# A change to a kernel

A Trainium2 kernel in raw Bass for eight cores. Each change is traced through the code before it is run; then its result is given, and at the end why.

## The inputs

From the reference program:

~~~python
D_MODEL = 1024
BATCH = 1
SEQ = 1024
DEPTH = 1
N_MEM = 256
MLSTM_HEADS = 4
MLSTM_HEAD_DIM = D_MODEL // 8
SB_HEADS = 4
SB_HEAD_DIM = D_MODEL // 16
MEM_HEADS = 4
MEM_HEAD_DIM = D_MODEL // 16
D_MLSTM = MLSTM_HEADS * MLSTM_HEAD_DIM
D_SB = SB_HEADS * SB_HEAD_DIM
D_MEMX = MEM_HEADS * MEM_HEAD_DIM
D_MIX = D_MLSTM + D_SB + D_MEMX
CONV_WIDTH = 4
CHUNK = 128
Q_BLOCK = 128
EPS = 1e-6
SPLIT_SIZES = (D_MLSTM,) * 5 + (MLSTM_HEADS, MLSTM_HEADS) + (D_SB,) * 4 + (D_MEMX,) * 2
D_IN = sum(SPLIT_SIZES)
kernel_name = "hybrid_mlstm_stickbreak_memxattn_layer"
_drawn_inputs = setup_inputs
def setup_inputs(seed: int = 0) -> dict:
    key = jax.random.key(seed)
    ks = jax.random.split(key, 16)
    f32 = jnp.float32
    nrm = lambda k, s: jax.random.normal(k, s, f32)
    return {
        "x": nrm(ks[0], (BATCH, SEQ, D_MODEL)),
        "mem": nrm(ks[1], (BATCH, N_MEM, D_MODEL)),
        "g_pre": 1.0 + 0.05 * nrm(ks[2], (D_MODEL,)),
        "w_in": nrm(ks[3], (D_MODEL, D_IN)) * D_MODEL ** -0.5,
        "conv_w": nrm(ks[4], (CONV_WIDTH, 2 * D_MLSTM)) * CONV_WIDTH ** -0.5,
        "conv_b": 0.01 * nrm(ks[5], (2 * D_MLSTM,)),
        "i_bias": 0.1 * nrm(ks[6], (MLSTM_HEADS,)),
        "f_bias": jnp.linspace(3.0, 6.0, MLSTM_HEADS, dtype=f32) + 0.1 * nrm(ks[7], (MLSTM_HEADS,)),
        "g_mlstm_head": 1.0 + 0.05 * nrm(ks[8], (D_MLSTM,)),
        "g_sb_head": 1.0 + 0.05 * nrm(ks[9], (D_SB,)),
        "g_mem_head": 1.0 + 0.05 * nrm(ks[10], (D_MEMX,)),
        "g_mem": 1.0 + 0.05 * nrm(ks[11], (D_MODEL,)),
        "w_mem_kv": nrm(ks[12], (D_MODEL, 2 * D_MEMX)) * D_MODEL ** -0.5,
        "w_out": nrm(ks[13], (D_MIX, D_MODEL)) * D_MIX ** -0.5,
        "g_post": 1.0 + 0.05 * nrm(ks[14], (D_MODEL,)),
    }
def setup_inputs(seed=0):
    import zlib
    import numpy as np
    out = dict(_drawn_inputs(seed))
    spreads = {}
    factors = {'conv_b': 21.575,
     'i_bias': 200.0,
     'g_mlstm_head': 15.199,
     'g_sb_head': 4.649,
     'g_mem_head': 4.639,
     'g_mem': 3.259}
    for name, (base, spread) in spreads.items():
        noise = np.random.default_rng([zlib.crc32(name.encode()), seed]).standard_normal(out[name].shape)
        drawn = base * np.exp(spread * noise) if base else spread * noise
        out[name] = __import__('jax').numpy.asarray(drawn.astype(out[name].dtype))
    for name, factor in factors.items():
        out[name] = (out[name] * factor).astype(out[name].dtype)
    return out
~~~

## The kernel

This version passes the check below. Parts that the changes do not touch are left out, as marked.

~~~python
from contextlib import ExitStack
import concourse.bass as bass
from concourse import mybir
ALU = mybir.AluOpType
ACT = mybir.ActivationFunctionType
AX_X = mybir.AxisListType.X
F32 = mybir.dt.float32
F32R = mybir.dt.float32r
BF16 = mybir.dt.bfloat16
NCORES = 8
P = 128
S = 1024
D = 1024
KT = D // P
NT = S // P
OWN = NT - 1
PRIOR = S - P
HALF = 512
NM = 256
H = 4
DH = 128
DA = 64
CW = 4
VW = DH + 1
HALO = 4
NQ = P + HALO
EPS = 1e-6
NEG = -1e30
C_QM, C_KM, C_VM, C_OM, C_ZM, C_IF = 0, 512, 1024, 1536, 2048, 2560
C_QS, C_KS, C_VS, C_ZS, C_QC, C_ZC = 2568, 2824, 3080, 3336, 3592, 3848
PT_CW, PT_CB, PT_GPRE, PT_GMEM, PT_GHEAD, N_PT = 0, 32, 40, 48, 56, 64
PW = 256
# ... lines 33 to 40 stand in the diff
             "z_m0": C_ZM, "z_m1": C_ZM + PW}
IN_PANELS = list(PANEL_COL)
# ... lines 43 to 53 stand in the diff
BANK |= {"q_sc": 0, "k_m00": 2, "k_m01": 3, "k_m10": 0, "k_m11": 1, "q_m0": 2, "q_m1": 3}
V_ORDER = [OWN] + list(range(OWN))
BANK |= {f"v_m0_{t}": n % 4 for n, t in enumerate(V_ORDER)}
BANK |= {"q_m2": 0, "q_m3": 1, "k_m20": 2, "k_m21": 3, "z_sc": 0, "k_m30": 2, "k_m31": 3}
BANK |= {f"v_m1_{t}": (1, 0, 2, 3)[n] for n, t in enumerate(V_ORDER[:4])}
BANK |= {"oz0": 1}
BANK |= {f"v_m1_{t}": (0, 2, 3)[n % 3] for n, t in enumerate(V_ORDER[4:])}
BANK |= {"oz1": 1, "out_b": 3, "out_a": 2}
GROUPS = list(BANK)
G = {name: n for n, name in enumerate(GROUPS)}
WARM_UP = 10
LOW = 2 * KT
WEIGHTS_STAY = [(0, i, k) for k in range(KT) for i in range(2)] + [(1, 0, k) for k in range(KT)]
WEIGHTS_MOVE = [(i, 0, k) for k in range(KT) for i in range(2)] + [(0, 1, k) for k in range(KT)]
PASSES = ((0, 0), (1, 0), (0, 1))
CONV = [("k", 0), ("k", 1), ("q", 0), ("q", 1), ("q", 2), ("q", 3), ("k", 2), ("k", 3)]
ROUNDS = [(0, 1), (2, 3), (4, 5), (6,)]
def hybrid_block(nc, x, x_t, gate_in, mem, mem_t, params, w_in, w_vs, w_mem, w_out, g_post, out):
    with ExitStack() as ctx:
        def sem(name):
# ... lines 74 to 109 left out
        panel_at("T", r_t, "wt")
        panel_at("K", r_kst, "wk")
        def home_of(name):
            return "VS" if name == "v_s" else HOME[name]
# ... lines 114 to 125 left out
        mt = place(again(r_kst), "mt", [P, 2, KT, NM], F32R)
        m_raw = place(again(r_kst, KT * NM * 4), "m_raw", [P, KT, NM])
        k_stack = place(again(r_kst), "k_stack", [P, H, S], F32R)
        xr_03 = place(again(r_t), "xr_03", [P, 4, D])
# ... lines 130 to 132 left out
        xr_45 = place(again(r_k), "xr_45", [P, 2, D])
# ... lines 134 to 139 left out
        xr_67 = place(again(r_v[0]), "xr_67", [P, 2, D])
        mraw = place(again(r_v[1]), "mraw", [P, 2, D])
        v_s = place(again(r_v[1]), "v_s", [P, NT, H * DA])
# ... lines 143 to 145 left out
        x_own, gpost = place(q, "x_own", [P, D]), place(q, "gpost", [P, D])
        rs_bc = place(again(r_bc), "rs_bc", [P, S])
        result = place(again(r_bc), "result", [P, D])
# ... lines 149 to 154 left out
        k_c = place(r_c, "k_c", [P, 2, NM])
# ... lines 156 to 167 left out
        rm_bc = place(q, "rm_bc", [P, NM])
# ... lines 169 to 175 left out
        gates = place(r_c, "gates", [P, D])
        r_gate["end"] = r_c["at"]
        q = again(r_gate)
        q_c = place(q, "q_c", [P, 2, P])
# ... lines 180 to 212 left out
        sso = place(r_c, "sso", [P, 2])
        rso = place(r_c, "rso", [P, 1])
        ps = ctx.enter_context(nc.psum_tensor("ps", [P, 8 * HALF], F32))
        def bank(b, n=HALF, off=0, parts=P):
            return ps[0:parts, b * HALF + off:b * HALF + off + n]
# ... lines 218 to 222 left out
        s_raw = {home: sem(f"s_raw_{home}") for home in ("S0", "S1", "S2", "T", "K", "H0", "H1", "H2")}
# ... lines 224 to 226 left out
        sq_act, sq_dve, means_ready, factors_ready, bc_done, bc_ready = (sem(n) for n in (
            "sq_act", "sq_dve", "means_ready", "factors_ready", "bc_done", "bc_ready"))
        norms_ready = sem("norms_ready")
        kc_copied, ks_copied, kc_scaled, ks_scaled, ks_high, ks_lowed = (sem(n) for n in (
            "kc_copied", "ks_copied", "kc_scaled", "ks_scaled", "ks_high", "ks_lowed"))
# ... lines 232 to 234 left out
        pj_done = sem("pj_done")
# ... lines 236 to 254 left out
        out_squared, res_ready = sem("out_squared"), sem("res_ready")
# ... lines 256 to 263 left out
        def release_of(name):
            return bank_free[BANK[name]], sum(BANK[n] == BANK[name] for n in GROUPS[:G[name] + 1])
# ... lines 266 to 280 left out
        def _(sp):
# ... lines 282 to 284 left out
            def panel(name, after=()):
                assert name == PANELS[len(fetched)], name
                before = [n for n in fetched if HOME[n] == HOME[name]]
                fetched.append(name)
                if before and before[-1] in LAST_USE:
                    sp.wait_ge(pj_done, G[LAST_USE[before[-1]]] + 1)
                src = (w_mem[("mem_k", "mem_v").index(name)] if name in ("mem_k", "mem_v") else w_vs if name == "v_s"
                       else w_out[int(name[3])] if name[:3] == "out" else w_in[IN_PANELS.index(name)])
                sp.dma_start(w_raw(name), src).then_inc(s_raw[HOME[name]], 16)
            for n in range(KT // 2):
                ks = slice(2 * n, 2 * n + 2)
                sp.dma_start(w_raw("k_s")[:, ks, :], w_in[IN_PANELS.index("k_s")][:, ks, :]).then_inc(s_ks[n], 16)
                sp.dma_start(x_raw[:, ks, 0:HALF], x_t[0][:, ks, :]).then_inc(s_xt[n], 16)
                if n == 0:
                    sp.dma_start(pt[:, :], params).then_inc(s_par, 16)
            fetched.append("k_s")
            for n in range(KT // 2):
                ks = slice(2 * n, 2 * n + 2)
                sp.dma_start(x_raw[:, ks, HALF:S], x_t[1][:, ks, :]).then_inc(s_xt[KT // 2 + n], 16)
            panel("mem_k")
# ... lines 305 to 312 stand in the diff
            panel("k_m0")
            panel("q_s")
            sp.wait_ge(sq_act, 2)
            sp.wait_ge(sq_dve, 2)
            panel("q_c")
            for h in range(H):
                sp.wait_ge(ks_lowed, h + 1)
                sp.dma_start(head_part(k_stack, h + 1)[:, h, :].bitcast(F32),
                             head_part(ks_low, h)[:, h // 2, :].bitcast(F32)).then_inc(ks_moved[h], 16)
            panel("v_m0")
            panel("q_m0")
            panel("k_m1")
            panel("q_m1")
# ... lines 326 to 334 stand in the diff
            sp.wait_ge(kv_done, len(ROUNDS))
            sp.wait_ge(n_done, 1)
            sp.dma_start(x_own[:, :], x[PRIOR:S, :]).then_inc(s_end, 16)
            sp.dma_start(gpost[:, :], bass.AP(g_post.tensor, 0, [[0, P], [1, D]])).then_inc(s_end, 16)
            panel("out2")
            panel("out3")
            sp.wait_ge(pj_done, G["v_m1_1"] + 1)
            panel("out0")
            sp.wait_ge(pj_done, G["v_m1_3"] + 1)
            panel("out1")
            for half in range(2):
                sp.wait_ge(res_ready, half + 1)
                cs = slice(HALF * half, HALF * half + HALF)
                sp.dma_start(out[:, cs], result[:, cs]).then_inc(s_result, 16)
            sp.wait_ge(s_result, 32)
        @block.gpsimd
        def _(pool):
            chain = Chain(pool, self_pool)
            chain(pool.memset(ident[:, :], 0.0))
            pool.affine_select(out=ident[:, :], in_=ident[:, :], compare_op=ALU.not_equal, fill=1.0, base=0,
# ... lines 355 to 368 left out
            pool.affine_select(out=maskb[:, :], in_=maskb[:, :], compare_op=ALU.is_gt, fill=NEG, base=0,
                               pattern=[[-1, P]], channel_multiplier=1)
            pool.affine_select(out=maskd[:, :], in_=maskd[:, :], compare_op=ALU.is_ge, fill=NEG, base=0,
                               pattern=[[1, P]], channel_multiplier=-1).then_inc(consts_ready, 1)
            lowered = []
            def low(name):
                assert name == LOW_POOL[len(lowered)], name
                lowered.append(name)
                pool.wait_ge(w_hi, HI_ORDER.index(name) + 1)
                raw, hi, lo = w_raw(name), w_part(name, 0), w_part(name, 1)
                for k in range(0, KT, PIECE):
                    ks = slice(k, k + PIECE)
                    ins = pool.tensor_tensor(lo[:, ks, :], raw[:, ks, :], hi[:, ks, :].bitcast(F32), ALU.subtract)
                ins.then_inc(w_lo, 1)
            low("v_s")
            low("k_m0")
            pool.wait_ge(bc_ready, 1)
            pool.wait_ge(ks_copied, 4)
            for m in range(2):
                for n in range(2):
# ... lines 389 to 410 stand in the diff
            low("out2")
            low("out0")
            low("out1")
        @block.tensor
        def _(pe):
            htp, mtp = (ht[:, 0], ht[:, 1]), (mt[:, 0], mt[:, 1])
            def wait_high(name):
                pe.wait_ge(w_hi, HI_ORDER.index(name) + 1)
            def wait_low(name):
                if name in LOW_DVE:
                    pe.wait_ge(w_lo_dve, LOW_DVE.index(name) + 1)
                else:
                    pe.wait_ge(w_lo, LOW_POOL.index(name) + 1)
            def open_group(name):
                before = [n for n in GROUPS[:G[name]] if BANK[n] == BANK[name]]
                if before:
                    pe.wait_ge(*release_of(before[-1]))
                return BANK[name]
            def product(dst, stat, move, passes, panel, first=0, end=3 * KT):
                for n in range(first, end):
# ... lines 431 to 437 left out
            def features(name, panel, a, tok, first=0, end=3 * KT, src=htp):
                if first == 0:
                    open_group(name)
                last = product(bank(BANK[name], tok.stop - tok.start),
                               lambda i, k: w_part(panel, i)[:, k, P * a:P * a + P],
                               lambda j, k: src[j][:, k, tok], WEIGHTS_STAY, panel, first, end)
                if end == 3 * KT:
                    last.then_inc(pj_done, 1)
                return last
            def tokens(name, panels, t, src=htp):
                open_group(name)
                for a, panel in enumerate(panels):
                    n = VSW if panel == "v_s" else PW
                    last = product(bank(BANK[name], n, PW * a), lambda i, k: src[i][:, k, P * t:P * t + P],
                                   lambda j, k: w_part(panel, j)[:, k, 0:n], WEIGHTS_MOVE, panel)
                last.then_inc(pj_done, 1)
            def token_part(name, panel, t, part):
                if part == 0:
                    open_group(name)
                last = product(bank(BANK[name], PW), lambda i, k: htp[i][:, k, P * t:P * t + P],
                               lambda j, k: w_part(panel, j)[:, k, :], WEIGHTS_MOVE, panel, KT * part, KT * part + KT)
                if part == 2:
                    last.then_inc(pj_done, 1)
# ... lines 461 to 466 left out
                for n in range(KT // 2):
                    if half == 0:
                        pe.wait_ge(ks_hi, n + 1)
                    for k in (2 * n, 2 * n + 1):
                        pe.wait_ge(lo_done, KT * half + k + 1)
                        for a in range(2):
                            features(f"k_s{half}{a}", "k_s", a, tok, 2 * k, 2 * k + 2)
                    if n:
                        if half == 0:
                            pe.wait_ge(ks_lo, n)
                        for a in range(2):
                            features(f"k_s{half}{a}", "k_s", a, tok, LOW + 2 * n - 2, LOW + 2 * n)
                if half == 0:
                    pe.wait_ge(ks_lo, KT // 2)
                for a in range(2):
                    features(f"k_s{half}{a}", "k_s", a, tok, LOW + KT - 2)
            pe.wait_ge(m_lo, KT)
            for n in range(2):
                features(f"mem_k{n}", "mem_k", n, slice(0, NM), src=mtp)
            for t in range(2):
# ... lines 487 to 493 stand in the diff
                                         ident[:, :], start=True, stop=True)
                    last.then_inc(bc_done, 1)
            tokens("q_sc", ("q_s", "q_c"), OWN)
            def gate_sums():
                pe.wait_ge(lf_ready, 1)
                pe.wait_ge(consts_ready, 1)
                pe.matmul(bank(7, OWN * H, H), tri[:, 0, :], lf[:, 0:OWN, :], start=True, stop=False,
                          skip_group_check=True)
                pe.matmul(bank(7, OWN * H), ones[:, :], lf_behind[:, :, :], start=False, stop=False,
                          skip_group_check=True)
                pe.matmul(bank(7, H, NT * H), tri[:, 1, :], lf[:, OWN, :], start=False, stop=True,
                          skip_group_check=True).then_inc(sums_done, 1)
            def key_part(a, half, part):
                features(f"k_m{a}{half}", f"k_m{a // 2}", a % 2, slice(HALF * half, HALF * half + HALF), KT * part,
                         KT * part + KT)
            def queries_turned():
                pe.wait_ge(qt_ready, 1)
                pe.wait_ge(bc_ready, 2)
                for m in range(2):
# ... lines 513 to 553 left out
            def sb_values(h):
# ... lines 555 to 557 left out
                for t in range(NT):
                    last = pe.matmul(bank(7, DA, DA * h), share_of(h)[:, P * t:P * t + P],
                                     v_s[:, t, DA * h:DA * h + DA], start=(t == 0), stop=(t == NT - 1))
                last.then_inc(av_done, 1)
            def own_queries(m):
# ... lines 563 to 572 left out
                last.then_inc(pj_done, 1)
            def mem_scores():
# ... lines 575 to 577 left out
                for h in range(H):
                    last = pe.matmul(bank(4 + h % 2, NM, NM * (h // 2)), head_part(q_c, h)[:, h // 2, :],
                                     head_part(k_c, h)[:, h // 2, :], start=True, stop=True)
# ... lines 581 to 599 left out
            def own_scores(p):
# ... lines 601 to 607 left out
                for n, h in enumerate((2 * p, 2 * p + 1)):
# ... lines 609 to 622 left out
            def turn_keys(p, r):
# ... lines 624 to 631 left out
                for j, t in enumerate(ROUNDS[r]):
# ... lines 633 to 636 left out
            def add_state(p, r):
# ... lines 638 to 642 left out
                for j, t in enumerate(ROUNDS[r]):
# ... lines 644 to 734 left out
            tokens("z_sc", ("z_s", "z_c"), OWN)
# ... lines 736 to 743 left out
            tokens("oz0", ("o_m0", "z_m0"), OWN)
# ... lines 745 to 760 left out
            tokens_of = lambda a, panel, first, end: product(
                bank(BANK["oz1"], PW, PW * a), lambda i, k: htp[i][:, k, PRIOR:S],
                lambda j, k: w_part(panel, j)[:, k, :], WEIGHTS_MOVE, panel, first, end)
            tokens_of(0, "o_m1", 0, LOW)
            inter(1)
            tokens_of(0, "o_m1", LOW, 3 * KT)
            tokens_of(1, "z_m1", 0, 3 * KT).then_inc(pj_done, 1)
            def y_part(k, i):
                return yt_sc[i][:, k - H, :] if k >= H else yt_m[k // 2][i][:, k % 2, :]
            def output_b(ks, first, last_of_all):
                for k in ks:
                    for n, (i, j) in enumerate(PASSES):
                        for a, panel in enumerate(("out2", "out3")):
                            ins = pe.matmul(bank(BANK["out_b"], PW, PW * a), y_part(k, i), w_part(panel, j)[:, k, :],
                                            start=(first and k == ks[0] and n == 0 and a == 0),
                                            stop=(last_of_all and k == ks[-1] and n == 2 and a == 1),
                                            skip_group_check=True)
                return ins
            def output_a(ks, first, last_of_all):
                for k in ks:
                    for n, (i, j) in enumerate(PASSES):
                        ins = pe.matmul(bank(BANK["out_a"]), y_part(k, i), htp[j][:, k, 0:HALF],
                                        start=(first and k == ks[0] and n == 0),
                                        stop=(last_of_all and k == ks[-1] and n == 2))
                return ins
            early = [4, 5, 6, 7, 0, 1]
            pe.wait_ge(yt_high, 2)
            pe.wait_ge(yt_low, 2)
            open_group("out_a")
            wait_low("out1")
# ... lines 791 to 798 stand in the diff
            output_a([2, 3], False, True).then_inc(pj_done, 1)
        @block.scalar
        def _(act):
            chain = Chain(act, self_act)
            def func(dst, src, f, **kwargs):
                return act.activation(dst, src, f, **kwargs)
            act.preload_act_table_set("natural_log_exp_and_others")
            raised = []
            def high(name):
                assert name == HI_ORDER[len(raised)], name
                raised.append(name)
                act.wait_ge(s_raw[HOME[name]], 16 * sum(HOME[n] == HOME[name] and n != "k_s"
                                                        for n in PANELS[:PANELS.index(name) + 1]))
                func(w_part(name, 0), w_raw(name), ACT.Copy).then_inc(w_hi, 1)
            def x_high(half, n):
                tok = slice(HALF * half, HALF * half + HALF)
                act.wait_ge(s_xt[KT // 2 * half + n], 16)
                for k in (2 * n, 2 * n + 1):
                    func(ht[:, 0, k, tok], x_raw[:, k, tok], ACT.Copy, scale=pt[:, PT_GPRE + k:PT_GPRE + k + 1]
                         ).then_inc(hi_done, 1)
            def copy_group(name, dst, n, copied, count):
                act.wait_ge(pj_done, G[name] + 1)
                func(dst, bank(BANK[name], n), ACT.Copy).then_inc(copied, 1)
                act.wait_ge(copied, count)
                act.sem_inc(bank_free[BANK[name]], 1)
            def squares(src, t):
                chain(func(ps[:, 4 * HALF:6 * HALF], src, ACT.Square, accum_out=ssx[:, t:t + 1]))
                act.sem_inc(sq_act, 1)
            act.wait_ge(s_par, 16)
            for n in range(KT // 2):
                act.wait_ge(s_ks[n], 16)
                ks = slice(2 * n, 2 * n + 2)
                func(w_part("k_s", 0)[:, ks, :], w_raw("k_s")[:, ks, :], ACT.Copy).then_inc(ks_hi, 1)
                x_high(0, n)
            for n in range(KT // 2):
                x_high(1, n)
            high("mem_k")
            act.wait_ge(s_mt, 16)
            for k in range(KT):
                func(mt[:, 0, k, :], m_raw[:, k, :], ACT.Copy, scale=pt[:, PT_GMEM + k:PT_GMEM + k + 1]
                     ).then_inc(m_hi, 1)
            for a in range(2):
                copy_group(f"k_s0{a}", k_s[:, a, 0:HALF], HALF, ks_copied, a + 1)
            high("mem_v")
            for a in range(2):
                copy_group(f"k_s1{a}", k_s[:, a, HALF:S], HALF, ks_copied, a + 3)
# ... lines 845 to 855 stand in the diff
            squares(mraw[:, 0, :], NT)
            for n in range(2):
                copy_group(f"mem_v{n}", v_c[:, n, :], NM, kc_copied, n + 3)
            act.wait_ge(means_ready, 1)
            chain(func(rsx[:, :], rsx[:, :], ACT.Ln))
            func(rsx[:, :], rsx[:, :], ACT.Exp, scale=-0.5).then_inc(factors_ready, 1)
            high("k_m0")
            high("q_s")
            act.wait_ge(bc_done, 1)
            func(rs_bc[:, :], ps[:, 4 * HALF:6 * HALF], ACT.Copy).then_inc(bc_ready, 1)
            func(rm_bc[:, :], bank(6, NM), ACT.Copy).then_inc(bc_ready, 1)
            high("q_c")
            for h in range(H):
                act.wait_ge(ks_scaled, h // 2 + 1)
                func(head_part(k_stack, h)[:, h, :], head_part(k_s, h)[:, h // 2, :], ACT.Copy).then_inc(ks_high, 1)
            act.wait_ge(fabs_ready, 1)
            chain(func(fabs[:, :, :], fabs[:, :, :], ACT.Exp, scale=-1.0))
            func(fabs[:, :, :], fabs[:, :, :], ACT.Ln, bias=onec[:, :]).then_inc(fsoft, 1)
            own_rs = rsx[:, OWN:OWN + 1]
            act.wait_ge(pj_done, G["q_sc"] + 1)
            b = BANK["q_sc"]
            for i in range(2):
                func(q_twice[:, :, i, :], bank(b, PW).rearrange("p (h e) -> p h e", h=H), ACT.Copy, scale=own_rs)
            func(sq[:, 0:PW], bank(b, PW, PW), ACT.Copy, scale=own_rs).then_inc(qt_ready, 1)
# ... lines 880 to 883 left out
            func(q_c[:, :, :].rearrange("p m t -> p (m t)"), bank(4, PW), ACT.Copy).then_inc(q_ready, 1)
            high("v_m0")
            act.wait_ge(mx_ready, 1)
            for h in range(H):
                at_max = 2 * (h % 2) + h // 2
                c = func(pc[:, NM * h:NM * h + NM], bank(4 + h % 2, NM, NM * (h // 2)), ACT.Exp,
                         bias=nmx[:, at_max:at_max + 1], scale=DA ** -0.5, accum_out=sums[:, h:h + 1])
# ... lines 891 to 894 left out
            for h in range(H):
                c = func(dm[:, h, :], dm[:, h, :], ACT.Exp, bias=cols[:, NT + 1, h:h + 1])
            c.then_inc(d_ready, 1)
            act.preload_act_table_set("sigmoid_and_others")
            def conv_first(kind, a):
                src, first, dst, c = conv_tile(kind, a)
                act.wait_ge(cv_scaled, conv_no(kind, a))
                func(dst, src[:, first:], ACT.Identity, bias=pt[:, PT_CB + c:PT_CB + c + 1],
                     scale=pt[:, PT_CW + 3 * KT + c:PT_CW + 3 * KT + c + 1]).then_inc(cv_first, 1)
# ... lines 904 to 908 left out
            def sb_keep(h):
# ... lines 910 to 912 left out
                func(keep_of(h)[:, :], z, ACT.Sigmoid, scale=-(DA ** -0.5)).then_inc(k_ready, 1)
            def sb_beta(h):
                if h:
                    act.wait_ge(t_done, 2 * h)
                func(beta[:, :], z, ACT.Sigmoid, scale=DA ** -0.5).then_inc(b_ready, 1)
            def copy_values(p, n, t):
                name = f"v_m{p}_{t}"
                act.wait_ge(pj_done, G[name] + 1)
                func(v_m[p][:, t, :, 0:DH], bank(BANK[name], PW).rearrange("p (h e) -> p h e", h=2), ACT.Copy,
                     scale=rsx[:, t:t + 1]).then_inc(v_ready[p], 1)
                act.wait_ge(v_ready[p], n + 1)
                act.sem_inc(bank_free[BANK[name]], 1)
# ... lines 925 to 927 left out
            def norm_factors(n, cs):
                act.preload_act_table_set("natural_log_exp_and_others")
                act.wait_ge(means_ready, n + 1)
                chain(func(means[:, cs], means[:, cs], ACT.Ln))
                func(means[:, cs], means[:, cs], ACT.Exp, scale=-0.5).then_inc(norms_ready, 1)
            def turned_high(n, dst, width, first):
                act.wait_ge(yt_done, n)
                for m in range(width // P):
                    c = func(dst[0][:, m, :], bank(6, P, P * m), ACT.Copy,
                             scale=pt[:, PT_GHEAD + first + m:PT_GHEAD + first + m + 1])
                c.then_inc(yt_high, 1)
            sb_keep(0)
            sb_beta(0)
            turned_shares(0)
            sb_keep(1)
            turned_shares(1)
            high("q_m0")
            sb_beta(1)
            sb_keep(2)
            conv_first("k", 0)
            sb_beta(2)
            sb_keep(3)
            sb_beta(3)
            conv_sigmoid("k", 0)
            conv_first("k", 1)
            act.wait_ge(mem_sums_done, 1)
            for n, t in enumerate(V_ORDER[:2]):
                copy_values(0, n, t)
            conv_sigmoid("k", 1)
# ... lines 957 to 970 stand in the diff
            high("v_m1")
            conv_first("q", 2)
# ... lines 973 to 979 stand in the diff
            conv_sigmoid("k", 2)
            norm_factors(1, slice(0, 2 * H + 2))
            act.preload_act_table_set("sigmoid_and_others")
            high("z_m0")
            high("o_m1")
            conv_first("k", 3)
            copy_values(1, 0, V_ORDER[0])
            turned_high(1, yt_sc, HALF, H)
            copy_values(1, 1, V_ORDER[1])
            conv_sigmoid("k", 3)
            for n, t in enumerate(V_ORDER[2:4]):
                copy_values(1, n + 2, t)
            high("z_m1")
            def gate_sigmoid(p):
                act.wait_ge(pj_done, G[f"oz{p}"] + 1)
                if p:
                    act.wait_ge(z_gated, 1)
                func(og[:, :], bank(BANK[f"oz{p}"]), ACT.Sigmoid, scale=own_rs).then_inc(oz_sig, 1)
            gate_sigmoid(0)
            copy_values(1, 4, V_ORDER[4])
            high("out2")
            copy_values(1, 5, V_ORDER[5])
            high("out3")
            turned_high(2, yt_m[0], PW, 0)
            copy_values(1, 6, V_ORDER[6])
            high("out0")
            copy_values(1, 7, V_ORDER[7])
            high("out1")
# ... lines 1008 to 1018 stand in the diff
            chain = Chain(dve, self_dve)
            def squares(src, t):
                chain(dve.scalar_tensor_tensor(out=ps[:, 6 * HALF:8 * HALF], in0=src, scalar=1.0, in1=src, op0=ALU.mult,
                                               op1=ALU.mult, accum_out=ssx[:, t:t + 1]))
                dve.sem_inc(sq_dve, 1)
            def x_low(half, n):
                tok = slice(HALF * half, HALF * half + HALF)
                for k in (2 * n, 2 * n + 1):
                    dve.wait_ge(hi_done, KT * half + k + 1)
                    dve.scalar_tensor_tensor(out=ht[:, 1, k, tok], in0=x_raw[:, k, tok],
                                             scalar=pt[:, PT_GPRE + k:PT_GPRE + k + 1],
                                             in1=ht[:, 0, k, tok].bitcast(F32), op0=ALU.mult, op1=ALU.subtract
                                             ).then_inc(lo_done, 1)
            lowered = []
            def low(name):
                assert name == LOW_DVE[len(lowered)], name
                lowered.append(name)
                dve.wait_ge(w_hi, HI_ORDER.index(name) + 1)
                dve.tensor_tensor(w_part(name, 1), w_raw(name), w_part(name, 0).bitcast(F32), ALU.subtract
                                  ).then_inc(w_lo_dve, 1)
# ... lines 1039 to 1047 left out
            low("mem_k")
# ... lines 1049 to 1053 left out
            low("mem_v")
            dve.wait_ge(ident_ready, 1)
            dve.tensor_copy(sel[:, :, :], ident[0:H, 0:H].unsqueeze(2).broadcast_to([H, H, P]))
            dve.wait_ge(s_x[0], 16)
            dve.wait_ge(warm_ready, 1)
            squares(xr_03[:, 1, :], 1)
            squares(xr_03[:, 3, :], 3)
            dve.wait_ge(s_x[1], 16)
            squares(xr_45[:, 1, :], 5)
            dve.wait_ge(s_x[2], 16)
            squares(xr_67[:, 1, :], 7)
            dve.wait_ge(s_mem, 16)
            squares(mraw[:, 1, :], NT + 1)
            dve.wait_ge(sq_act, 5)
            dve.tensor_scalar(rsx[:, :], ssx[:, :], 1.0 / D, EPS, ALU.mult, ALU.add).then_inc(means_ready, 1)
            dve.wait_ge(factors_ready, 1)
            def low_part_of_keys(h):
                dve.wait_ge(ks_high, h + 1)
                dve.tensor_tensor(head_part(ks_low, h)[:, h // 2, :], head_part(k_s, h)[:, h // 2, :],
                                  head_part(k_stack, h)[:, h, :].bitcast(F32), ALU.subtract).then_inc(ks_lowed, 1)
            for t in range(NT):
                dve.wait_ge(pj_done, G[f"v_s{t}"] + 1)
                b = BANK[f"v_s{t}"]
# ... lines 1077 to 1082 stand in the diff
            def per_head(t):
                return t.unsqueeze(2).broadcast_to([P, NT, H])
            dve.wait_ge(s_gate, 16)
            chain(dve.tensor_tensor(gt[:, :, :], gt[:, :, :], gbias.unsqueeze(1).broadcast_to([P, NT, 2 * H]), ALU.add))
            i_pre, f_pre = gt[:, :, 0:H], gt[:, :, H:2 * H]
            dve.scalar_tensor_tensor(out=fabs[:, :, :], in0=f_pre, scalar=-1.0, in1=f_pre, op0=ALU.mult, op1=ALU.max
                                     ).then_inc(fabs_ready, 1)
            chain(dve.tensor_scalar(okneg[:, :], ok, -1.0, -NEG, ALU.add, ALU.mult))
            chain(dve.tensor_tensor(la[:, :, :], i_pre, per_head(ok), ALU.mult))
            chain(dve.tensor_tensor(la[:, :, :], la[:, :, :], per_head(okneg[:, :]), ALU.add))
            dve.wait_ge(fsoft, 1)
            chain(dve.scalar_tensor_tensor(out=lf[:, :, :], in0=f_pre, scalar=0.0, in1=fabs[:, :, :], op0=ALU.min,
                                           op1=ALU.subtract))
            chain(dve.tensor_tensor(lf[:, :, :], lf[:, :, :], per_head(ok), ALU.mult))
            dve.wait_ge(consts_ready, 1)
            for h in range(H):
                ins = dve.tensor_tensor_scan(lf_behind[:, ::-1, h], ones[:, 0:OWN], lf[:, OWN - 1::-1, h], 0.0,
                                             ALU.mult, ALU.add)
            ins.then_inc(lf_ready, 1)
            dve.wait_ge(sums_done, 1)
            prior = la[:, 0:OWN, :]
            chain(dve.tensor_tensor(prior, prior, bank(7, OWN * H, H).rearrange("p (t h) -> p t h", h=H), ALU.add))
# ... lines 1105 to 1129 left out
            dve.tensor_tensor(dm[:, :, :], bank(7).rearrange("p (h t) -> p h t", h=H),
                              maskd[:, :].unsqueeze(1).broadcast_to([P, H, P]), ALU.add).then_inc(dm_masked, 1)
            def conv_scale(kind, a):
                src = conv_tile(kind, a)[0]
                if kind == "q":
                    b = BANK[f"q_m{a}"]
                    dve.wait_ge(pj_done, G[f"q_m{a}"] + 1)
                    chain(dve.tensor_copy(q_lo[:, :], bank(b, NQ, NQ)))
                    chain(dve.tensor_tensor(src, bank(b, NQ), q_lo[:, :], ALU.add))
                    dve.sem_inc(bank_free[b], 1)
                    dve.tensor_tensor(src, src, rs_bc[:, PRIOR - HALO:S], ALU.mult).then_inc(cv_scaled, 1)
                else:
                    b = BANK[f"k_m{a}0"]
                    dve.wait_ge(pj_done, G[f"k_m{a}1"] + 1)
# ... lines 1144 to 1147 left out
            def conv_taps(kind, a):
# ... lines 1149 to 1151 left out
                for j in (2, 1, 0):
# ... lines 1153 to 1155 left out
                    ins = dve.scalar_tensor_tensor(out=o, in0=src[:, max(first - back, 0):width - back], scalar=w,
                                                   in1=o, op0=ALU.mult, op1=ALU.add)
# ... lines 1158 to 1214 left out
            chain(dve.tensor_reduce(ss8[:, :], ob, AX_X, ALU.add))
            chain(dve.tensor_tensor(ss8[:, :], ss8[:, :], r8[:, :], ALU.mult))
            chain(dve.tensor_tensor(ss8[:, :], ss8[:, :], r8[:, :], ALU.mult))
            chain(dve.tensor_scalar(ss8[:, :], ss8[:, :], 1.0 / DA, EPS, ALU.mult, ALU.add))
# ... lines 1219 to 1245 left out
            def pair_sums(p):
                hs = slice(2 * p, 2 * p + 2)
                dve.wait_ge(inter_done, p + 1)
                for n in range(2):
                    h = 2 * p + n
                    ins = dve.scalar_tensor_tensor(out=ns[:, h, :], in0=bank(7, VW, VW * n),
                                                   scalar=cols[:, OWN, h:h + 1], in1=ns[:, h, :], op0=ALU.mult,
                                                   op1=ALU.add)
# ... lines 1254 to 1261 left out
                chain(dve.tensor_reduce(ss4[:, hs], y3, AX_X, ALU.add))
                chain(dve.tensor_tensor(ss4[:, hs], ss4[:, hs], r4[:, hs], ALU.mult))
                chain(dve.tensor_tensor(ss4[:, hs], ss4[:, hs], r4[:, hs], ALU.mult))
                dve.tensor_scalar(ss4[:, hs], ss4[:, hs], 1.0 / DH, EPS, ALU.mult, ALU.add).then_inc(means_ready, 1)
# ... lines 1266 to 1269 left out
            def gate_pair(p):
                b = BANK[f"oz{p}"]
# ... lines 1272 to 1311 left out
            chain(dve.scalar_tensor_tensor(out=gates[:, HALF:D], in0=bank(BANK["z_sc"]), scalar=own_rs,
                                           in1=gates[:, HALF:D], op0=ALU.mult, op1=ALU.mult))
            dve.sem_inc(bank_free[BANK["z_sc"]], 1)
# ... lines 1315 to 1320 left out
            dve.tensor_tensor(gates[:, HALF:D], gates[:, HALF:D], os_[:, :, :].rearrange("p h e -> p (h e)"), ALU.mult
                              ).then_inc(y_sc, 1)
            conv_scale("k", 3)
            conv_taps("k", 3)
            dve.memset(v_m[1][:, :, :, DH:VW], 1.0).then_inc(ones_set, 1)
            conv_gate("k", 3)
            turned_low(1, yt_sc, HALF, H)
            weighted_keys(1, 0)
            gate_pair(0)
            pair_factors(0)
            pair_out(0)
            weighted_keys(1, 1)
            weighted_keys(1, 2)
            turned_low(2, yt_m[0], PW, 0)
            weighted_keys(1, 3)
            decayed_scores(1)
            low("out3")
            first_values(1)
            state_copy(1)
            pair_sums(1)
            gate_pair(1)
            pair_factors(1)
# ... lines 1343 to 1354 stand in the diff
                dve.scalar_tensor_tensor(out=result[:, cs], in0=result[:, cs], scalar=rso[:, :], in1=x_own[:, cs],
                                         op0=ALU.mult, op1=ALU.add).then_inc(res_ready, 1)
def kernel(**inputs):
    import numpy as np
    import concourse.bacc as bacc
    from concourse.bass_utils import run_bass_kernel_spmd
    nc = bacc.Bacc("TRN2", target_bir_lowering=False, num_devices=1)
    f32 = mybir.dt.float32
    whole = np.ascontiguousarray
    def panels(w, cols, n):
        return whole(np.stack([w.reshape(KT, P, w.shape[1])[:, :, c:c + n].transpose(1, 0, 2) for c in cols]))
    def columns(a):
        return a.reshape(-1, P).T
    x = whole(inputs["x"])[0]
    mem = whole(inputs["mem"])[0]
    w_in = inputs["w_in"]
    g_head = np.concatenate([inputs[n] for n in ("g_mlstm_head", "g_sb_head", "g_mem_head")])
    w_vs = np.concatenate([panels(w_in, [C_VS], PW)[0], panels(w_in, [C_IF], GW)[0]], axis=2)
    shared = {
        "in_mem": mem,
        "in_mem_t": whole(mem.T.reshape(KT, P, NM).transpose(1, 0, 2)),
# ... lines 1376 to 1380 left out
        "in_w_out": panels(inputs["w_out"], range(0, D, PW), PW),
        "in_g_post": whole(inputs["g_post"]),
    }
    bias = np.concatenate([inputs["i_bias"], inputs["f_bias"]])
    maps = []
    for c in range(NCORES):
        own_x = np.zeros((S, D), x.dtype)
# ... lines 1388 to 1390 left out
        gate_in[:, NT:] = bias
        turned = own_x.T.reshape(KT, P, 2, HALF).transpose(2, 1, 0, 3)
# ... lines 1393 to 1396 left out
    args.append(nc.dram_tensor("out", (P, D), f32, kind="ExternalOutput").ap())
# ... lines 1398 to 1400 left out
~~~

## The check

Each version is built for the chip and then run in the instruction-level simulator with its race detector on. The run must end, and the outputs must be finite and agree with the reference within bounds. A version can fail by a data race, a semaphore race, a deadlock, NaN or inf, wrong values, a read of memory that it has not written, or a refusal by the build. The simulator fills memory that was never written with NaN and refuses most reads of bytes that still belong to an earlier tile.

## Change 1, to the kernel above

~~~diff
--- before.py
+++ after.py
@@ -33,8 +33,8 @@
 GW = 2 * H
 VSW = PW + GW
 HOME = {"k_s": "S0", "mem_k": "S1", "mem_v": "S2", "v_s": "S0", "k_m0": "S1", "q_s": "S2", "q_c": "T", "v_m0": "S0",
-        "q_m0": "S2", "k_m1": "S1", "q_m1": "S2", "z_c": "K", "o_m0": "T", "v_m1": "S0", "z_s": "S2", "z_m0": "K",
-        "o_m1": "S2", "z_m1": "S1", "out2": "T", "out3": "K", "out0": "H0", "out1": "H1"}
+        "q_m0": "S2", "k_m1": "S1", "q_m1": "S2", "z_c": "K", "z_s": "T", "v_m1": "S0", "o_m0": "S2", "z_m0": "K",
+        "o_m1": "T", "z_m1": "S1", "out2": "S2", "out3": "K", "out0": "H0", "out1": "H1"}
 PANELS = list(HOME)
 PANEL_COL = {"k_s": C_KS, "q_s": C_QS, "q_c": C_QC, "k_m0": C_KM, "k_m1": C_KM + PW, "q_m0": C_QM, "q_m1": C_QM + PW,
              "z_s": C_ZS, "z_c": C_ZC, "v_m0": C_VM, "v_m1": C_VM + PW, "o_m0": C_OM, "o_m1": C_OM + PW,
@@ -43,11 +43,11 @@
 LAST_USE = {"k_s": "k_s11", "mem_k": "mem_k1", "mem_v": "mem_v1", "v_s": "v_s7", "k_m0": "k_m11", "q_s": "q_sc",
             "q_m0": "q_m1", "v_m0": "v_m0_6", "k_m1": "k_m31", "q_m1": "q_m3", "z_s": "z_sc", "z_c": "z_sc",
             "o_m0": "oz0", "z_m0": "oz0"}
-HI_ORDER = ["mem_k", "mem_v", "v_s", "k_m0", "q_s", "q_c", "v_m0", "q_m0", "k_m1", "z_c", "q_m1", "o_m0", "v_m1",
-            "z_s", "z_m0", "o_m1", "z_m1", "out2", "out3", "out0", "out1"]
-LOW_POOL = ["v_s", "k_m0", "q_s", "q_c", "v_m0", "q_m0", "k_m1", "z_c", "q_m1", "o_m0", "v_m1", "z_s", "z_m0", "o_m1",
+HI_ORDER = ["mem_k", "mem_v", "v_s", "k_m0", "q_s", "q_c", "v_m0", "q_m0", "k_m1", "q_m1", "z_c", "z_s", "v_m1",
+            "o_m0", "z_m0", "o_m1", "z_m1", "out2", "out3", "out0", "out1"]
+LOW_POOL = ["v_s", "k_m0", "q_c", "v_m0", "q_m0", "k_m1", "q_m1", "z_c", "z_s", "v_m1", "o_m0", "z_m0", "o_m1",
             "z_m1", "out2", "out0", "out1"]
-LOW_DVE = ["mem_k", "mem_v", "out3"]
+LOW_DVE = ["mem_k", "mem_v", "q_s", "out3"]
 PIECE = 2
 BANK = {"k_s00": 0, "k_s01": 1, "k_s10": 2, "k_s11": 3, "mem_k0": 0, "mem_k1": 1, "mem_v0": 2, "mem_v1": 3}
 BANK |= {f"v_s{t}": t % 4 for t in range(NT)}
@@ -305,8 +305,8 @@
             sp.dma_start(m_raw[:, :, :], mem_t).then_inc(s_mt, 16)
             panel("mem_v")
             sp.dma_start(xr_03[:, :, :], x3[:, 0:4, :]).then_inc(s_x[0], 16)
+            panel("v_s")
             sp.dma_start(xr_45[:, :, :], x3[:, 4:6, :]).then_inc(s_x[1], 16)
-            panel("v_s")
             sp.dma_start(xr_67[:, :, :], x3[:, 6:8, :]).then_inc(s_x[2], 16)
             sp.dma_start(mraw[:, :, :], mem3).then_inc(s_mem, 16)
             sp.dma_start(gate_par[:, :], gate_in).then_inc(s_gate, 16)
@@ -326,9 +326,9 @@
             sp.wait_ge(z_done, H)
             panel("z_c")
             sp.wait_ge(av_done, H)
+            panel("z_s")
+            panel("v_m1")
             panel("o_m0")
-            panel("v_m1")
-            panel("z_s")
             panel("z_m0")
             panel("o_m1")
             panel("z_m1")
@@ -389,22 +389,21 @@
                     ks = slice(HALF * n, HALF * n + HALF)
                     ins = pool.tensor_tensor(k_s[:, m, ks], k_s[:, m, ks], rs_bc[:, ks], ALU.mult)
                 ins.then_inc(ks_scaled, 1)
+            low("q_c")
             pool.wait_ge(bc_ready, 2)
             pool.wait_ge(factors_ready, 1)
             pool.wait_ge(kc_copied, 4)
             pool.tensor_tensor(k_c[:, :, :], k_c[:, :, :], rm_bc[:, :].unsqueeze(1).broadcast_to([P, 2, NM]), ALU.mult)
             pool.tensor_tensor(v_c[:, :, :], v_c[:, :, :], rsx[:, NT:NT + 2].unsqueeze(2).broadcast_to([P, 2, H * DA]),
                                ALU.mult).then_inc(kc_scaled, 1)
-            low("q_s")
-            low("q_c")
             low("v_m0")
             low("q_m0")
             low("k_m1")
+            low("q_m1")
             low("z_c")
-            low("q_m1")
+            low("z_s")
+            low("v_m1")
             low("o_m0")
-            low("v_m1")
-            low("z_s")
             low("z_m0")
             low("o_m1")
             low("z_m1")
@@ -487,7 +486,7 @@
                 tokens(f"mem_v{t}", ("mem_v",), t, mtp)
             for t in range(NT):
                 tokens(f"v_s{t}", ("v_s",), t)
-                if t == 3:
+                if t == 2:
                     pe.wait_ge(factors_ready, 1)
                     for m in range(NT + 2):
                         last = pe.matmul(bank(4 + m // 4, P, P * (m % 4)), rsx[:, m:m + 1].broadcast_to([P, P]),
@@ -791,8 +790,9 @@
             output_a(early, True, False)
             open_group("out_b")
             wait_low("out3")
-            output_b(early, True, False)
+            output_b(early[:4], True, False)
             turn_m(1)
+            output_b(early[4:], False, False)
             pe.wait_ge(yt_high, 3)
             pe.wait_ge(yt_low, 3)
             output_b([2, 3], False, True).then_inc(pj_done, 1)
@@ -845,11 +845,11 @@
             act.wait_ge(s_x[0], 16)
             squares(xr_03[:, 0, :], 0)
             squares(xr_03[:, 2, :], 2)
+            for n in range(2):
+                copy_group(f"mem_k{n}", k_c[:, n, :], NM, kc_copied, n + 1)
             high("v_s")
             act.wait_ge(s_x[1], 16)
             squares(xr_45[:, 0, :], 4)
-            for n in range(2):
-                copy_group(f"mem_k{n}", k_c[:, n, :], NM, kc_copied, n + 1)
             act.wait_ge(s_x[2], 16)
             squares(xr_67[:, 0, :], 6)
             act.wait_ge(s_mem, 16)
@@ -957,14 +957,14 @@
             high("k_m1")
             for n, t in enumerate(V_ORDER[2:4]):
                 copy_values(0, n + 2, t)
+            high("q_m1")
             high("z_c")
-            high("q_m1")
             for n, t in enumerate(V_ORDER[4:6]):
                 copy_values(0, n + 4, t)
             conv_first("q", 0)
             conv_first("q", 1)
             copy_values(0, 6, V_ORDER[6])
-            high("o_m0")
+            high("z_s")
             copy_values(0, 7, V_ORDER[7])
             conv_sigmoid("q", 0)
             conv_sigmoid("q", 1)
@@ -973,7 +973,7 @@
             conv_first("q", 3)
             conv_sigmoid("q", 2)
             conv_sigmoid("q", 3)
-            high("z_s")
+            high("o_m0")
             conv_first("k", 2)
             act.wait_ge(pj_done, G["z_sc"] + 1)
             func(gates[:, HALF:D], bank(BANK["z_sc"]), ACT.Sigmoid, scale=own_rs).then_inc(zsc_sig, 1)
@@ -1008,11 +1008,13 @@
             gate_sigmoid(1)
             norm_factors(2, slice(2 * H + 2, 3 * H))
             turned_high(3, yt_m[1], PW, 2)
-            for n, name in enumerate(("out_b", "out_a")):
-                act.wait_ge(pj_done, G[name] + 1)
-                func(bank(4 + n), bank(BANK[name]), ACT.Square, accum_out=sso[:, n:n + 1]).then_inc(out_squared, 1)
-            act.wait_ge(means_ready, 4)
-            chain(func(rso[:, :], rso[:, :], ACT.Ln))
+            act.wait_ge(pj_done, G["out_b"] + 1)
+            func(bank(4), bank(BANK["out_b"]), ACT.Square, accum_out=sso[:, 0:1]).then_inc(out_squared, 1)
+            act.wait_ge(pj_done, G["out_a"] + 1)
+            func(bank(5), bank(BANK["out_a"]), ACT.Square, accum_out=sso[:, 1:2]).then_inc(out_squared, 1)
+            act.wait_ge(out_squared, 2)
+            act.wait_ge(means_ready, 3)
+            chain(func(rso[:, :], sso[:, 1:2], ACT.Ln, scale=1.0 / D, bias=sso[:, 0:1]))
             func(rso[:, :], rso[:, :], ACT.Exp, scale=-0.5).then_inc(norms_ready, 1)
         @block.vector
         def _(dve):
@@ -1077,6 +1079,8 @@
                 dve.tensor_scalar(gt[:, t, :], bank(b, GW, PW), rsx[:, t:t + 1], None, ALU.mult)
                 chain(dve.tensor_scalar(v_s[:, t, :], bank(b, PW), rsx[:, t:t + 1], None, ALU.mult))
                 dve.sem_inc(bank_free[b], 1)
+                if t == 2:
+                    low("q_s")
                 if t in (5, 6):
                     low_part_of_keys(2 * (t - 5))
                     low_part_of_keys(2 * (t - 5) + 1)
@@ -1343,12 +1347,12 @@
             pair_out(1)
             turned_low(3, yt_m[1], PW, 2)
             dve.wait_ge(s_end, 32)
+            dve.wait_ge(out_squared, 1)
+            dve.tensor_scalar(sso[:, 0:1], sso[:, 0:1], 1.0 / D, EPS, ALU.mult, ALU.add).then_inc(means_ready, 1)
             for n, (name, first) in enumerate((("out_b", HALF), ("out_a", 0))):
                 dve.wait_ge(out_squared, n + 1)
                 chain(dve.tensor_tensor(result[:, first:first + HALF], bank(BANK[name]), gpost[:, first:first + HALF],
                                         ALU.mult))
-            chain(dve.tensor_tensor(rso[:, :], sso[:, 0:1], sso[:, 1:2], ALU.add))
-            dve.tensor_scalar(rso[:, :], rso[:, :], 1.0 / D, EPS, ALU.mult, ALU.add).then_inc(means_ready, 1)
             dve.wait_ge(norms_ready, 3)
             for half in range(2):
                 cs = slice(HALF * half, HALF * half + HALF)
~~~

### Trace

**Step 1, the diff in order.**
- HOME: z_s moves to T, o_m0 to S2, o_m1 to T, out2 to S2. PANELS becomes ..., z_c, z_s, v_m1, o_m0, z_m0, ...
- HI_ORDER, LOW_POOL: reordered. q_s moves to LOW_DVE.
- SP: v_s is fetched before xr_45; then z_s, v_m1, o_m0.
- Pool: low("q_s") goes, low("q_c") precedes the k_c/v_c scaling, later lows are reordered.
- PE: the rsx broadcasts (banks 4 to 6) come after v_s2 instead of v_s3. output_b is split around turn_m(1).
- ACT: mem_k copies move ahead of high("v_s"); highs are reordered. The tail adds `act.wait_ge(out_squared, 2)`, changes the means_ready wait from 4 to 3, and gives Ln scale 1/D and bias `sso[:, 0:1]`.
- DVE: low("q_s") at t == 2. The tail rewrites `sso[:, 0:1]` in place after out_squared 1 and increments means_ready; the old rso sum goes.

**Step 2, panel homes.** Does a fetch overwrite a live panel? T holds q_c, z_s, o_m1. z_s follows q_c, which has no LAST_USE entry, but SP has passed `sp.wait_ge(av_done, H)`. The PE issues and completes its matmuls in order, so whether q_sc precedes sb_values matters; the call is left out, though the same wait guarded o_m0 in T and the functions are laid out after q_sc. o_m1 waits for z_s's z_sc. S2 holds mem_v, q_s, q_m0, q_m1, o_m0, out2: o_m0 waits for q_m3 and out2 for oz0. Both waits are printed through LAST_USE. Raw counts for T are 16, 32, 48, each fetch gated by use of the one before, so partial DMA increments of two fetches do not mix.

**Step 3, order asserts.** ACT's calls read mem_k, mem_v, v_s, k_m0, q_s, q_c, v_m0, q_m0, k_m1, q_m1, z_c, z_s, v_m1, o_m0, z_m0, o_m1, z_m1, out2, out3, out0, out1, equal to HI_ORDER. Pool: v_s, k_m0, q_c, v_m0, q_m0, k_m1, q_m1, z_c, z_s, v_m1, o_m0, z_m0, o_m1, z_m1, out2, out0, out1, equal to LOW_POOL. DVE: mem_k, mem_v, q_s, out3. SP's calls match PANELS where printed. The asserts hold.

**Step 4, a cycle at low("q_s")?** DVE at t = 2 waits for w_hi 5. ACT reaches high("q_s") after means_ready 1, which DVE gave before its loop, and high("k_m0"). Neither waits for bc_done. The q_s fetch needs mem_v1, ahead of v_s on PE. PE can fill v_s0 to v_s2 and v_s3 meanwhile, and v_s4 to v_s6 use freed banks 0 to 2. DVE resumes. No cycle. The operands are a plain SBUF subtraction, the same form as mem_k.

**Step 5, early broadcasts.** Banks 4 to 7 had the squares. `pe.wait_ge(factors_ready, 1)` follows means_ready, which follows `dve.wait_ge(sq_act, 5)` and DVE's own chained squares, so those writes are complete. ACT's copies still wait for bc_done. Pool's low("q_c") needs high("q_c"), after both bc_ready increments; ks_scaled has already been issued before it. kc_scaled comes later, but nothing printed in that chain needs it to raise q_c.

**Step 6, mem_k copies and xr_45.** mem_k0 and mem_k1 need k_s00/k_s01 copied out of banks 0 and 1, which ACT did earlier. The kc_copied counts remain 1, 2, 3, 4. v_s waits for k_s11, which needs no xr_45. No deadlock arises.

**Step 7, later highs.** high("z_s") waits for the fetch after av_done, exactly where o_m0's did. Next v_m1 waits for v_m0_6, then o_m0 for q_m3; conv q 3 has already passed by then. z_m0 and o_m1 wait for z_sc, whose gate copy precedes their highs on ACT. Pool's order agrees with this, so z_s is lowered before v_m1 and z_sc can run.

**Step 8, output_b split.** early[:4] = [4, 5, 6, 7] starts bank 3 once, with start on k = 4, n = 0, a = 0. The second half of the bank finds its bits clear and overwrites. turn_m(1)'s body is left out, but turned_high reads its result in bank 6, not bank 3, so its starts do not clear bank 3's bits. early[4:] = [0, 1] has first False and adds. yt_high 2 and yt_low 2 were awaited. [2, 3] closes the sum. Sound.

**Step 9, the tail's means_ready.** The increments are listed: rsx means give 1; pair_sums(0) gives 2; pair_sums(1) gives 3; the tail gives 4. ACT's consumers agree: norm_factors(1) waits for 2, norm_factors(2) waits for 3. The old last wait was 4, the count that includes the tail's increment.
The new one is `act.wait_ge(means_ready, 3)`. ACT has already passed 3 in `norm_factors(2, ...)`, so this wait orders nothing further.

**Step 10, who writes the bias?** ACT's first Square writes `sso[:, 0:1]` and signals out_squared 1. DVE then runs `dve.tensor_scalar(sso[:, 0:1], sso[:, 0:1], 1.0 / D, EPS, ...)` and raises means_ready to 4. ACT finishes the out_a Square, waits for out_squared 2 (its own increments) and runs Ln with `bias=sso[:, 0:1]`. Does any other edge from DVE to ACT cover it? After the DVE write come result products and a wait for norms_ready 3, which run from ACT to DVE. PE's last groups wait for yt_low 3 from turned_low(3), which is before the rewrite in DVE's stream. Nothing returns from the rewrite. If ACT wins, the bias is the raw sum of squares; usually DVE would win, since output_a [2, 3] and a Square lie between, and the numbers would be right. The two accesses still have no order.

**Step 11, rest of the tail.** With the rewrite in time, Ln sees sso1/D + sso0/D + EPS, the right mean. Its accumulator input is completed by out_squared 2. DVE's first read of sso waits for out_squared 1. The result reads in banks 3 and 2 follow ACT's Squares. norms_ready reaches 3 from this Exp.

**Step 12, forecast.** No refusal or deadlock appears in the printed lines. The one fault is the DVE write of `sso[:, 0:1]` against ACT's bias read, unordered because the threshold stays at 3 where the matching increment is the fourth. The race detector should report it whatever the timing; wrong values are only possible on an unlucky schedule. The forecast is a data race.

Verdict before the run: it fails with a data race (chance of passing: 4 in 100).

### Result

The version failed with a data race.

~~~text
RaceCondition: Single-core race (core 0)
READ(sso_149) without proper synchronization with prior op WRITE(sso_149) which is DVE instruction #219, but this READ is only synchronized with DVE instructions through #218.
Prior Instruction I-2979 : DVE TensorScalarPtr wait:S[out_squared]>=1 out=[dt.float32@sso_149_set:[[2, 128], [1, 1]]] in=[dt.float32@sso_149_set:[[2, 128], [1, 1]], 0.0009765625, 0.000001] op0=AluOpType.mult reverse0=False op1=AluOpType.add reverse1=False apply_transpose=False is_tensor_scalar_addr=False is_scalar_tensor_tensor=False is_tensor_tensor_scan=False negate_second_output=False  update:S[means_ready]++1
Current Instruction I-2492 : ACT Activation wait:S[means_ready]>=3 out=[dt.float32@rso_150_set:[[1, 128], [1, 1]]] in=[dt.float32@sso_149_set+1:[[2, 128], [1, 1]], dt.float32@sso_149_set:[[2, 128], [1, 1]], 0.0009765625, 0] func=ActivationFunctionType.Ln  update:S[self_act]++1
~~~

## Trying a fix

Step 10 found this race and step 9 its count. DVE #219 is the rewrite of `sso[:, 0:1]` that raises means_ready to 4; I-2492 is ACT's Ln reading it as bias behind `means_ready>=3`, already met by #218 or earlier. The last wait needs 4 again.

~~~diff
--- before.py
+++ after.py
@@ -1014,5 +1014,5 @@
             func(bank(5), bank(BANK["out_a"]), ACT.Square, accum_out=sso[:, 1:2]).then_inc(out_squared, 1)
             act.wait_ge(out_squared, 2)
-            act.wait_ge(means_ready, 3)
+            act.wait_ge(means_ready, 4)
             chain(func(rso[:, :], sso[:, 1:2], ACT.Ln, scale=1.0 / D, bias=sso[:, 0:1]))
             func(rso[:, :], rso[:, :], ACT.Exp, scale=-0.5).then_inc(norms_ready, 1)
~~~

means_ready gains four increments: the rsx means, two from pair_sums and the tail's rewrite. Waiting for 4 therefore orders the Ln behind the rewrite. DVE's rewrite needs only out_squared 1, which ACT signals earlier, and s_end, so no cycle arises. The remaining risk is a second fault hidden by this one, such as the early z_s fetch into T or the split of output_b; the printed lines show none. Chance of passing: 88 in 100.

The patched version passed the check.

The run confirms that waiting for the rewrite's own increment removes the race and exposes no second fault; the patched version was not run on a chip. The patch cures the fault and adds no more order than Ln's bias needs. It gives up only the unordered start of Ln before the rewrite and keeps the rest of the change. The early z_s fetch and the split output_b passed with everything else, not in a run of their own. The fourth count rests partly on a pair_sums(0) call that is not printed, which the try did not say.

## Why change 1 failed

The deciding rule comes from the code's counts: where no other edge orders a read after a write, the threshold does so only if it takes in the write's own increment or one that is ordered after the write. Before the change the wait for 4 did so: Ln read `rso`, which DVE's `tensor_scalar` wrote and whose completion was the fourth increment. The Trainium skill's architecture overview says the engines run in parallel and are ordered only by semaphores, so on a chip Ln could read the raw sum as its bias; how often is not known from the run.

The trace in hindsight. The forecast was right, by the reported cause. Steps 9 and 10 decided it.

Step 2 leans on the left-out sb_values call, step 8 on turn_m's left-out body, and step 9 on a pair_sums(0) call that is not printed.

The patched version differs only in the wait and passes, so the panel homes, the order of highs and lows, the early broadcasts and the split output_b hold under the check.

To carry over. When a change makes one engine write an operand that another reads, list every increment of the semaphore between them. Check that the reader's threshold takes in the write's own increment or one ordered after the write, unless another edge already orders the two.
